# A change to a kernel

A Trainium2 kernel in Tile. Each change is traced through the code before it is run; then its result is given, and at the end why.

## The inputs

From the reference program:

~~~python
D_MODEL = 1024
BATCH = 1
SEQ = 2048
DEPTH = 1
N_MIXERS = 2
POOL_EXPAND = 2
D_POOL = POOL_EXPAND * D_MODEL
POOL_WINDOWS = (2, 4, 8, 16)
N_POOL_GROUPS = len(POOL_WINDOWS)
POOL_GROUP = D_POOL // N_POOL_GROUPS
HEAD_DIM = 64
N_HEADS = D_MODEL // HEAD_DIM
N_KV = 4
HPG = N_HEADS // N_KV
D_ATT = N_HEADS * HEAD_DIM
D_KV = N_KV * HEAD_DIM
N_BRANCH = 3
CMP_BLOCK = 32
CMP_STRIDE = 16
CMP_HIDDEN = 4 * HEAD_DIM
SEL_BLOCK = 64
SEL_TOPN = 8
WINDOW = 256
Q_BLOCK = 64
NSA_SPLITS = (D_ATT, D_KV, D_KV, D_KV, D_KV, D_KV, D_KV, D_ATT, N_BRANCH * N_HEADS)
NSA_VALUE_SLOTS = (2, 4, 6)
D_NSA_IN = sum(NSA_SPLITS)
N_POOL_LAYERS = (DEPTH + N_MIXERS - 1) // N_MIXERS
N_NSA_LAYERS = DEPTH // N_MIXERS
DN_ALPHA = (2.0 * DEPTH) ** 0.25
DN_BETA = (8.0 * DEPTH) ** -0.25
LN_EPS = 1e-5
NEG_INF = -1e30
FORCE_SCORE = 1e9
kernel_name = 'hybrid_pool_nsa_deepnorm'
_drawn_inputs = setup_inputs
def setup_inputs(seed: int = 0) -> dict:
    key = jax.random.key(seed)
    k = jax.random.split(key, 16)
    nA, nB = N_POOL_LAYERS, N_NSA_LAYERS
    def nrm(kk, shape, scale):
        return jax.random.normal(kk, shape, jnp.float32) * scale
    pool_col = jnp.asarray(np.concatenate([np.full(D_POOL, DN_BETA), np.ones(D_POOL)]), dtype=jnp.float32)
    nsa_col = jnp.asarray(np.concatenate([np.full(n, DN_BETA if s in NSA_VALUE_SLOTS else 1.0)
                                          for s, n in enumerate(NSA_SPLITS)]), dtype=jnp.float32)
    return {
        'x': nrm(k[0], (BATCH, SEQ, D_MODEL), 1.0),
        'ln_g': 1.0 + nrm(k[1], (DEPTH, D_MODEL), 0.02),
        'ln_b': nrm(k[2], (DEPTH, D_MODEL), 0.02),
        'pool_w_in': nrm(k[3], (nA, D_MODEL, 2 * D_POOL), D_MODEL ** -0.5) * pool_col,
        'pool_w_grp': nrm(k[4], (nA, N_POOL_GROUPS, POOL_GROUP, POOL_GROUP), POOL_GROUP ** -0.5),
        'pool_scale': 1.0 + nrm(k[5], (nA, D_POOL), 0.02),
        'pool_w_out': nrm(k[6], (nA, D_POOL, D_MODEL), D_POOL ** -0.5 * DN_BETA),
        'nsa_w_in': nrm(k[7], (nB, D_MODEL, D_NSA_IN), D_MODEL ** -0.5) * nsa_col,
        'nsa_cmp_pos_k': nrm(k[8], (nB, CMP_BLOCK, HEAD_DIM), 0.02),
        'nsa_cmp_w1_k': nrm(k[9], (nB, CMP_BLOCK * HEAD_DIM, CMP_HIDDEN), (CMP_BLOCK * HEAD_DIM) ** -0.5),
        'nsa_cmp_w2_k': nrm(k[10], (nB, CMP_HIDDEN, HEAD_DIM), CMP_HIDDEN ** -0.5),
        'nsa_cmp_pos_v': nrm(k[11], (nB, CMP_BLOCK, HEAD_DIM), 0.02),
        'nsa_cmp_w1_v': nrm(k[12], (nB, CMP_BLOCK * HEAD_DIM, CMP_HIDDEN), (CMP_BLOCK * HEAD_DIM) ** -0.5),
        'nsa_cmp_w2_v': nrm(k[13], (nB, CMP_HIDDEN, HEAD_DIM), CMP_HIDDEN ** -0.5),
        'nsa_w_out': nrm(k[14], (nB, D_ATT, D_MODEL), D_ATT ** -0.5 * DN_BETA),
    }
def setup_inputs(seed=0):
    import zlib
    import numpy as np
    out = dict(_drawn_inputs(seed))
    spreads = {}
    factors = {'ln_b': 2.781, 'pool_scale': 8.0}
    for name, (base, spread) in spreads.items():
        noise = np.random.default_rng([zlib.crc32(name.encode()), seed]).standard_normal(out[name].shape)
        drawn = base * np.exp(spread * noise) if base else spread * noise
        out[name] = __import__('jax').numpy.asarray(drawn.astype(out[name].dtype))
    for name, factor in factors.items():
        out[name] = (out[name] * factor).astype(out[name].dtype)
    return out
~~~

## The kernel

This version passes the check below. Lines that stand in the diff are not repeated here, as marked.

~~~python
from contextlib import ExitStack
import concourse.bass as bass
import concourse.tile as tile
from concourse import mybir
from concourse._compat import with_exitstack
F32 = mybir.dt.float32
F32R = mybir.dt.float32r
AF = mybir.ActivationFunctionType
OP = mybir.AluOpType
P = 128
S = 2048
D = 1024
DP = 2048
NG = 4
GC = DP // NG
WINDOWS = (2, 4, 8, 16)
ALPHA = 2.0 ** 0.25
EPS = 1e-5
HS = S // 2
# ... lines 20 to 315 stand in the diff
    import concourse.bacc as bacc
# ... lines 317 to 323 stand in the diff
        "wuT": w_in[:, :DP].T,
        "wz": wz,
        "wg": np.asarray(inputs["pool_w_grp"])[0],
        "scale": np.asarray(inputs["pool_scale"])[0].reshape(NT, P).T,
        "wo": np.asarray(inputs["pool_w_out"])[0],
# ... lines 329 to 335 stand in the diff
        arrays[f"in_{name}"] = a
        args[name] = nc.dram_tensor(f"in_{name}", a.shape, mybir.dt.from_np(a.dtype), kind="ExternalInput").ap()
    out = nc.dram_tensor("out_y", _OUT, F32, kind="ExternalOutput").ap()
    with tile.TileContext(nc) as tc:
        pool_mixer_kernel(tc, **args, out=out.rearrange("b s d -> (b s) d"))
    r = run_bass_kernel_spmd(nc, [arrays], core_ids=[0])
    return r.results[0]["out_y"]
~~~

## The check

Each version is built for the chip and then run in the instruction-level simulator with its race detector on. The run must end, and the outputs must be finite and agree with the reference within bounds. A version can fail by a data race, a semaphore race, a deadlock, NaN or inf, wrong values, a read of memory that it has not written, or a refusal by the build. The simulator fills memory that was never written with NaN and refuses most reads of bytes that still belong to an earlier tile. Tile gives a tile its slot at its first write; tiles of one tag take their slots in the order in which the code first writes them, while other ready work may be reordered; a deadlock over slots is found when the kernel is built. The race detector takes semaphore waits and drains, with what follows from them, as order. Queue order serves between TensorE's matmuls and transposes, except in the row-tile case below; on another engine it does not order a compute instruction's write after an earlier compute instruction's read, whatever the distance. It also counts as data races, when nothing orders them, two engines on one PSUM bank and 32-partition quadrant, reads included; two matmuls from different row tiles of one tiling mode into one bank and quadrant; and two Pool instructions in which different Q7 cores both read or both write the same 16 partitions, the cores being counted from each operand's start partition. A wait on an engine's compute instruction covers its earlier compute instructions. Most reads of SBUF or PSUM bytes last written under another tensor's name are refused, padding included.

## Change 1, to the kernel above

~~~diff
--- before.py
+++ after.py
@@ -20,296 +20,567 @@
 KD = D // P
 KC = GC // P
 NT = DP // P
+NP = NT // 2
 MT = HS // P
 B = 512
 OFF = 16
 WARM = 19
+ORDER = (4, 5, 6, 7, 2, 3, 0, 1)
+W2 = 5
+RAW = 3
+BUDGET = 4.2
+SCRATCH = 1024
+A_SLOT = (0, 1, 4, 3, 5, 6, 2)
+class Task:
+    def __init__(self, ready, due, cost, run):
+        self.ready, self.due, self.cost, self.run = ready, due, cost, run
 @with_exitstack
 def pool_mixer_kernel(ctx: ExitStack, tc, x, xT, wuT, wz, wg, scale, wo, ln_g, ln_b, out):
     nc = tc.nc
     const = ctx.enter_context(tc.tile_pool(name="const", bufs=1))
-    big = ctx.enter_context(tc.tile_pool(name="big", bufs=1))
-    xp = ctx.enter_context(tc.tile_pool(name="xp", bufs=KD))
-    st = ctx.enter_context(tc.tile_pool(name="st", bufs=6))
-    wk = ctx.enter_context(tc.tile_pool(name="wk", bufs=8))
+    xp = ctx.enter_context(tc.tile_pool(name="xp", bufs=KD // 2))
+    wp = ctx.enter_context(tc.tile_pool(name="wp", bufs=W2))
+    rp = ctx.enter_context(tc.tile_pool(name="rp", bufs=RAW))
+    zp = ctx.enter_context(tc.tile_pool(name="zp", bufs=2))
+    vp = ctx.enter_context(tc.tile_pool(name="vp", bufs=1))
+    np_ = ctx.enter_context(tc.tile_pool(name="np", bufs=2))
     sm = ctx.enter_context(tc.tile_pool(name="sm", bufs=4))
-    ps = ctx.enter_context(tc.tile_pool(name="ps", bufs=4, space=bass.MemoryType.PSUM))
+    ps = ctx.enter_context(tc.tile_pool(name="ps", bufs=8, space=bass.MemoryType.PSUM))
     dr = ctx.enter_context(tc.tile_pool(name="dr", bufs=1, space=bass.MemoryType.DRAM))
-    gw = [big.tile([P, KC, HS], F32, name=f"gw{g}") for g in range(NG)]
     halo = const.tile([P, NT, OFF], F32, name="halo")
     sc = const.tile([P, NT], F32, name="sc")
     inv = const.tile([P, OFF], F32, name="inv")
     mhalf = const.tile([P, 1], F32, name="mhalf")
     gain = const.tile([P, D], F32, name="gain")
     shift = const.tile([P, D], F32, name="shift")
-    wp = [dr.tile([P, KC, HS], F32, name=f"wp{g}") for g in range(NG)]
+    wv_d = [dr.tile([P, 2, KD // 2, 2 * P], F32, name=f"wv{p}") for p in range(NP)]
+    ws_d = {(k, p): [dr.tile([P, 2, 2 if i < 3 else 1, B], F32, name=f"ws{k}{p}_{i}") for i in range(4)]
+            for p in range(NP) for k in "zv"}
+    g_d = [[dr.tile([P, 7, B], F32, name=f"g{h}_{p}") for p in range(NP)] for h in range(2)]
+    wo_d = [[dr.tile([P, 2, B], F32, name=f"wo{j}_{k}") for k in range(NP)] for j in range(7)]
+    t1_d = [dr.tile([P, B], F32, name=f"t1_{k}") for k in range(NP)]
+    t2_d = [dr.tile([P, B], F32, name=f"t2_{k}") for k in range(NP)]
     def f32(ap):
         return ap.bitcast(F32)
-    def load(src):
-        raw = st.tile([P, B], F32, name="raw")
-        nc.sync.dma_start(raw[:, :src.shape[1]], src)
-        return raw
-    def split(src, hi=None, lo=None):
-        if hi is None:
-            hi = st.tile([P, B], F32R, name="hi")
-            lo = st.tile([P, B], F32R, name="lo")
-            if len(src.shape) == 3:
-                a = src.shape[1]
-                h, l = (t.rearrange("p (a b) -> p a b", a=a) for t in (hi, lo))
-            else:
-                h, l = hi, lo
-        else:
-            h, l = hi, lo
-        nc.scalar.activation(h, src, AF.Copy)
-        nc.vector.tensor_sub(l, src, f32(h))
-        return hi, lo
+    def psum():
+        return ps.tile([P, B], F32, name="acc")
+    stores = []
+    taken = {"raw": 0, "w2": 0}
+    places = {"raw": RAW, "w2": W2}
+    def take(kind):
+        for t in [t for t in stores if t[2] is not None and t[2][0] == kind and t[2][1] <= taken[kind] - places[kind]]:
+            stores.remove(t)
+            t[1]()
+        taken[kind] += 1
+    def raw_tile():
+        take("raw")
+        return rp.tile([P, 4, B], F32, name="raw")
+    def w2_tile():
+        take("w2")
+        return wp.tile([P, 2, 2, B], F32R, name="w2")
+    def split(hi, lo, src):
+        nc.scalar.activation(hi, src, AF.Copy)
+        nc.vector.tensor_sub(lo, src, f32(hi))
     def mm3(o, a, b, first, last):
         (ah, al), (bh, bl) = a, b
-        nc.tensor.matmul(o, ah, bh, start=first, stop=False)
-        nc.tensor.matmul(o, ah, bl, start=False, stop=False)
-        nc.tensor.matmul(o, al, bh, start=False, stop=last)
-    def psum():
-        return ps.tile([P, 2, B], F32, name="acc")
-    xs = {}
-    def x_piece(h, i):
-        k, b = divmod(i, 2)
-        if b == 0:
-            xs[h, k] = (xp.tile([P, HS], F32R, name="xh"), xp.tile([P, HS], F32R, name="xl"))
-        s0 = h * HS + b * B
-        raw = load(xT[k * P:(k + 1) * P, s0:s0 + B])
-        split(raw, xs[h, k][0][:, b * B:(b + 1) * B], xs[h, k][1][:, b * B:(b + 1) * B])
-    units = []
+        nc.tensor.matmul(o, ah, bh, start=first, stop=False, skip_group_check=True)
+        nc.tensor.matmul(o, ah, bl, start=False, stop=False, skip_group_check=True)
+        nc.tensor.matmul(o, al, bh, start=False, stop=last, skip_group_check=True)
+    def sums(t, a11, a21, a12, a22):
+        def one():
+            nc.vector.scalar_tensor_tensor(t[:, 0], a21, -1.0, a22, op0=OP.mult, op1=OP.subtract)
+            nc.vector.scalar_tensor_tensor(t[:, 1], t[:, 0], -1.0, a11, op0=OP.mult, op1=OP.subtract)
+        def two():
+            nc.vector.tensor_sub(t[:, 2], a11, a21)
+            nc.vector.tensor_sub(t[:, 3], a12, t[:, 1])
+        return one, two
+    steps = []
+    jobs = []
+    queue = []
+    now = [-1]
+    written = set()
+    def step(run, reads=()):
+        steps.append((run, list(reads)))
+        return len(steps) - 1
+    class Part:
+        def __init__(self, first, last, cost, run, w2=True, ready=-1):
+            self.first, self.last, self.cost, self.run, self.w2, self.ready = first, last, cost, run, w2, ready
+    class Job:
+        def __init__(self, raws, load, parts, until=None, needs=()):
+            self.raws, self.load, self.parts, self.until, self.needs = raws, load, parts, until, needs
+            self.left, self.loaded = len(parts), False
+        def done(self):
+            return self.left == 0 and (self.until is None or now[0] >= self.until)
+    def store(f, late=2, kind=None):
+        stores.append((now[0] + late, f, (kind, taken[kind] - 1) if kind else None))
+    def later(ready, due, cost, run):
+        queue.append(Task(ready, due, cost, run))
     accs = {}
-    def fold_load(g, c):
-        r = g * GC + c * P
-        return [load(wg[g, c * P:(c + 1) * P, :])] + [
-            load(wuT[r:r + P, b * B:(b + 1) * B]) for b in range(2)]
-    def fold_prep(g, c, raws):
-        return [split(r) for r in raws]
-    def fold_run(g, c, parts):
-        if c == 0:
-            accs[g] = [psum() for _ in range(4)]
-        wgp = parts[0]
-        for m in range(KD):
-            wu = parts[1 + m // 4]
-            cols = slice((m % 4) * P, (m % 4 + 1) * P)
-            mm3(accs[g][m // 2][:, m % 2, :], (wu[0][:, cols], wu[1][:, cols]), wgp, c == 0, c == KC - 1)
-    def fold_post(g, c):
-        if c == KC - 1:
-            v = gw[g].rearrange("p c (k i) -> p c k i", i=P)
-            for q in range(4):
-                for j in range(2):
-                    src = accs[g][q][:, j, :].rearrange("p (c i) -> p c i", i=P)
-                    if j == 0:
-                        nc.scalar.activation(v[:, :, 2 * q + j, :], src, AF.Copy)
+    def fold(g, c):
+        me, w = {}, {}
+        def load():
+            r = g * GC + c * P
+            me["raw"] = raw = raw_tile()
+            nc.sync.dma_start(raw[:, 2], wg[g, c * P:(c + 1) * P, :])
+            for b in range(2):
+                nc.sync.dma_start(raw[:, b], wuT[r:r + P, b * B:(b + 1) * B])
+        def part0():
+            w["g"] = t = w2_tile()
+            split(t[:, 0, 0], t[:, 1, 0], me["raw"][:, 2])
+        def part1():
+            w["u"] = t = w2_tile()
+            for b in range(2):
+                split(t[:, 0, b], t[:, 1, b], me["raw"][:, b])
+        def run():
+            if c == 0:
+                accs[g] = [psum() for _ in range(KD)]
+            for m in range(KD):
+                cols = slice((m % 4) * P, (m % 4 + 1) * P)
+                mm3(accs[g][m], (w["u"][:, 0, m // 4, cols], w["u"][:, 1, m // 4, cols]),
+                    (w["g"][:, 0, 0], w["g"][:, 1, 0]), c == 0, c == KC - 1)
+        def evict():
+            for half in range(2):
+                e = zp.tile([P, 4, B], F32, name="z")
+                for k in range(4):
+                    if k % 2 == 0:
+                        nc.scalar.activation(e[:, k], accs[g][half * 4 + k], AF.Copy)
                     else:
-                        nc.vector.tensor_copy(v[:, :, 2 * q + j, :], src)
-            nc.scalar.dma_start(wp[g], gw[g])
-        x_piece(0, g * KC + c)
+                        nc.vector.tensor_copy(e[:, k], accs[g][half * 4 + k])
+                def out_(half=half, e=e):
+                    for q in range(2):
+                        nc.sync.dma_start(wv_d[2 * g + q][:, half], e[:, :, q * 2 * P:(q + 1) * 2 * P])
+                        written.add(("wv", 2 * g + q, half))
+                store(out_, 1)
+        s = step(run, [evict] if c == KC - 1 else [])
+        jobs.append(Job(1, load, [Part(s, s, 1, part0), Part(s, s, 2, part1)]))
+    xh, xl = {}, {}
+    def x_job(h, k, half, first, ready):
+        me = {}
+        Q = B // 2
+        cols = slice(half * Q, (half + 1) * Q)
+        def load():
+            me["raw"] = raw_tile().rearrange("p a (b c) -> p (a b) c", b=2)
+            for a in range(2):
+                kk = k + a * KD // 2
+                src = xT[kk * P:(kk + 1) * P, h * HS:(h + 1) * HS].rearrange("p (a b) -> p a b", a=2)
+                nc.sync.dma_start(me["raw"][:, 2 * a:2 * a + 2], src[:, :, cols])
+        def p0():
+            if half == 0:
+                xh[h, k] = xp.tile([P, 7, B], F32R, name="xh")
+                xl[h, k] = xp.tile([P, 7, B], F32R, name="xl")
+            raw = me["raw"]
+            me["sums"] = sums(raw[:, 4:8], raw[:, 0], raw[:, 1], raw[:, 2], raw[:, 3])
+            me["sums"][0]()
+        def p1():
+            me["sums"][1]()
+        def part(a, b, c):
+            return lambda: split(xh[h, k][:, a:a + c, cols], xl[h, k][:, a:a + c, cols], me["raw"][:, b:b + c])
+        fs = ((1.4, p0), (1.4, p1), (2.4, lambda: (part(0, 0, 1)(), part(1, 2, 2)())), (2, part(3, 4, 4)))
+        return Job(1, load, [Part(first, first, c, f, w2=False, ready=ready) for c, f in fs])
     zs = {}
-    def up_load(h, t, kind):
+    def up(h, p, kind):
+        me, w, acc = {}, {}, {}
+        base = len(steps)
+        def load0():
+            me["raw"] = raw = raw_tile()
+            me["t"] = raw_tile()
+            src = wz[p] if kind == "z" else wv_d[p].rearrange("p a k c -> p (a k c)")
+            nc.sync.dma_start(raw.rearrange("p a b -> p (a b)"), src)
+        def blocks():
+            r = me["raw"].rearrange("p a b -> p (a b)").rearrange("p (h k c i) -> p h k c i", h=2, k=4, c=2)
+            t = me["t"].rearrange("p a (k i) -> p a k i", i=P)
+            return r, t
+        def spill(i):
+            t, d = w[i], ws_d[kind, p][i]
+            store(lambda: nc.sync.dma_start(d, f32(t if i < 3 else t[:, :, 0:1])), kind="w2")
+        def view(i, part, n):
+            return w[i][:, part, 0:n].rearrange("p a (k i) -> p (a k) i", i=P)
+        def p0():
+            w[0] = w2_tile()
+            r = me["raw"].rearrange("p a b -> p (a b)").rearrange("p (k c i) -> p k c i", c=2, i=P)
+            split(view(0, 0, 2), view(0, 1, 2), r[:, :, 0, :])
+            spill(0)
+        def p1():
+            r, t = blocks()
+            nc.vector.tensor_sub(t[:, 1], r[:, 0, :, 0, :], r[:, 0, :, 1, :])
+            nc.vector.tensor_add(t[:, 0], r[:, 1, :, 1, :], t[:, 1])
+        def p2():
+            w[1] = w2_tile()
+            split(w[1][:, 0], w[1][:, 1], me["t"][:, 0:2])
+            spill(1)
+        def p3():
+            r, t = blocks()
+            nc.vector.tensor_sub(t[:, 2], r[:, 1, :, 1, :], r[:, 0, :, 1, :])
+            nc.vector.tensor_sub(t[:, 3], r[:, 1, :, 0, :], t[:, 0])
+        def p4():
+            w[2] = w2_tile()
+            split(w[2][:, 0], w[2][:, 1], me["t"][:, 2:4])
+            spill(2)
+        def p5():
+            w[3] = w2_tile()
+            r, t = blocks()
+            split(view(3, 0, 1), view(3, 1, 1), r[:, 1, :, 1, :])
+            spill(3)
+        used = ((base, base + 1), (base + 2, base + 3), (base + 4, base + 6), (base + 5, base + 5))
+        if h == 0:
+            jobs.append(Job(2, load0, [Part(*used[0], 2, p0), Part(*used[1], 2, p1, w2=False), Part(*used[1], 2, p2),
+                                       Part(*used[2], 2, p3, w2=False), Part(*used[2], 2, p4), Part(*used[3], 1, p5)],
+                            needs=[("wv", p, a) for a in range(2) if kind == "v"]))
+        else:
+            def fetch(i):
+                def f():
+                    w[i] = w2_tile()
+                    nc.sync.dma_start(f32(w[i] if i < 3 else w[i][:, :, 0:1]), ws_d[kind, p][i])
+                return f
+            jobs.append(Job(0, None, [Part(*used[i], 0, fetch(i)) for i in range(4)]))
+        where = ((0, 0), (0, 1), (1, 0), (1, 1), (2, 0), (3, 0), (2, 1))
+        banks = "YZYWYWY"
+        def dest(c, half):
+            if kind == "z":
+                return me["c"][:, c, half * B:(half + 1) * B]
+            return me["c"][:, c, OFF + half * B:OFF + (half + 1) * B]
+        def product(j):
+            def run():
+                b = banks[j]
+                new = b not in acc
+                if new:
+                    acc[b] = psum()
+                i, n = where[j]
+                for k in range(4):
+                    cols = slice(k * P, (k + 1) * P)
+                    mm3(acc[b], (w[i][:, 0, n, cols], w[i][:, 1, n, cols]),
+                        (xh[h, k][:, A_SLOT[j]], xl[h, k][:, A_SLOT[j]]), new and k == 0, k == 3)
+            return run
+        def copy(o, a, func=AF.Copy):
+            return lambda: nc.scalar.activation(o(), a(), func)
+        def add(o, a):
+            return lambda: nc.vector.tensor_add(o(), o(), a())
+        def open_():
+            if kind == "z":
+                zs[p] = me["c"] = zp.tile([P, 2, HS], F32, name="z")
+            else:
+                me["c"] = vp.tile([P, 2, OFF + HS], F32, name="v")
+                if h == 0:
+                    nc.gpsimd.memset(me["c"][:, :, :OFF], 0.0)
+                else:
+                    nc.gpsimd.tensor_copy(me["c"][:, :, :OFF], halo[:, 2 * p:2 * p + 2, :])
+        fin = AF.Silu if kind == "z" else AF.Copy
+        reads = [
+            [open_, copy(lambda: dest(0, 0), lambda: acc["Y"])],
+            [add(lambda: dest(0, 0), lambda: acc["Z"])],
+            [copy(lambda: dest(1, 0), lambda: acc["Y"])],
+            [copy(lambda: dest(1, 1), lambda: acc["W"])],
+            [copy(lambda: dest(0, 1), lambda: acc["Y"]), add(lambda: dest(1, 1), lambda: dest(0, 1))],
+            [add(lambda: dest(1, 0), lambda: acc["W"])],
+            [copy(lambda: dest(0, 1), lambda: acc["Y"], fin)],
+        ]
         if kind == "z":
-            return [load(wz[t, :, b * B:(b + 1) * B]) for b in range(2)]
-        g, c = divmod(t, KC)
+            reads[2].append(copy(lambda: dest(0, 0), lambda: dest(0, 0), fin))
+            reads[6].append(lambda: nc.scalar.activation(me["c"][:, 1], me["c"][:, 1], fin))
+        for j in range(7):
+            step(product(j), reads[j])
+        if kind == "z":
+            return
+        end = base + 6
+        g = p // 2
+        win = WINDOWS[g]
+        state = {}
+        def add_shift(c, d):
+            def f():
+                v = me["c"][:, c]
+                s = state.get(c, v)
+                lo = OFF - (win - 2 * d)
+                n = np_.tile([P, OFF + HS], F32, name="n")
+                nc.vector.tensor_add(n[:, lo:], s[:, lo:], s[:, lo - d:OFF + HS - d])
+                state[c] = n
+            return f
+        def mean(c):
+            def f():
+                s, v = state[c], me["c"][:, c]
+                if h == 0:
+                    nc.vector.scalar_tensor_tensor(s[:, OFF:OFF + win - 1], s[:, OFF:OFF + win - 1], float(win),
+                                                   inv[:, :win - 1], op0=OP.mult, op1=OP.mult)
+                nc.vector.scalar_tensor_tensor(s[:, OFF:], s[:, OFF:], 1.0 / win, v[:, OFF:],
+                                               op0=OP.mult, op1=OP.subtract)
+            return f
+        def gate(c):
+            def f():
+                t = 2 * p + c
+                z = zs[p][:, c]
+                nc.vector.scalar_tensor_tensor(z, state[c][:, OFF:], sc[:, t:t + 1], z, op0=OP.mult, op1=OP.mult)
+            return f
+        due = end + 13
         if h == 0:
-            return [gw[g][:, c, b * B:(b + 1) * B] for b in range(2)]
-        return [load(wp[g][:, c, b * B:(b + 1) * B]) for b in range(2)]
-    def up_prep(h, t, kind, raws):
-        return [split(r) for r in raws]
-    def up_run(h, t, kind, parts):
-        accs[h, t, kind] = acc = psum()
-        for k in range(KD):
-            wh, wl = (w[:, (k % 4) * P:(k % 4 + 1) * P] for w in parts[k // 4])
-            xh, xl = xs[h, k]
-            cols = [slice(b * B, (b + 1) * B) for b in range(2)]
-            for b in range(2):
-                nc.tensor.matmul(acc[:, b, :], wh, xh[:, cols[b]], start=k == 0, stop=False)
-                nc.tensor.matmul(acc[:, b, :], wh, xl[:, cols[b]], start=False, stop=False)
-            for b in range(2):
-                nc.tensor.matmul(acc[:, b, :], wl, xh[:, cols[b]], start=False, stop=k == KD - 1)
-    def up_post(h, t, kind):
-        acc = accs.pop((h, t, kind)).rearrange("p a b -> p (a b)")
-        if kind == "z":
-            zs[t] = wk.tile([P, OFF + HS], F32, name="wk")
-            nc.scalar.activation(zs[t][:, :HS], acc, AF.Silu)
-            return
-        g, c = divmod(t, KC)
-        w = WINDOWS[g]
-        v = wk.tile([P, OFF + HS], F32, name="wk")
-        if h == 0:
-            nc.gpsimd.memset(v[:, :OFF], 0.0)
-        else:
-            nc.gpsimd.tensor_copy(v[:, :OFF], halo[:, t, :])
-        nc.scalar.activation(v[:, OFF:], acc, AF.Copy)
-        if h == 0:
-            nc.gpsimd.tensor_copy(halo[:, t, :], v[:, HS:])
-        s, d = v, 1
-        while d < w:
-            lo = OFF - (w - 2 * d)
-            n = wk.tile([P, OFF + HS], F32, name="wk")
-            nc.vector.tensor_add(n[:, lo:], s[:, lo:], s[:, lo - d:OFF + HS - d])
-            s, d = n, 2 * d
-        if h == 0:
-            nc.vector.scalar_tensor_tensor(s[:, OFF:OFF + w - 1], s[:, OFF:OFF + w - 1], float(w),
-                                           inv[:, :w - 1], op0=OP.mult, op1=OP.mult)
-        nc.vector.scalar_tensor_tensor(s[:, OFF:], s[:, OFF:], 1.0 / w, v[:, OFF:], op0=OP.mult, op1=OP.subtract)
-        nc.vector.scalar_tensor_tensor(gw[g][:, c, :], s[:, OFF:], sc[:, t:t + 1], zs.pop(t)[:, :HS],
-                                       op0=OP.mult, op1=OP.mult)
-    rs, stats = {}, {}
-    def down_load(h, n, k):
-        return load(wo[k * P:(k + 1) * P, n * B:(n + 1) * B])
-    def down_prep(h, n, k, raw):
-        g, c = divmod(k, KC)
-        return [split(raw)] + [split(gw[g][:, c, b * B:(b + 1) * B]) for b in range(2)]
-    def down_run(h, n, k, parts):
-        if k == 0:
-            accs[h, n] = [psum() for _ in range(MT // 2)]
-        for m in range(MT):
-            gp = parts[1 + m // 4]
-            cols = slice((m % 4) * P, (m % 4 + 1) * P)
-            mm3(accs[h, n][m // 2][:, m % 2, :], (gp[0][:, cols], gp[1][:, cols]), parts[0], k == 0, k == NT - 1)
-    later = []
-    def residual(h, m, c0, c1, acc, slot, slots=2, via_act=False):
-        if slot == 0:
-            rs[m] = wk.tile([P, OFF + HS], F32, name="wk")
-            stats[m] = sm.tile([P, slots, 6], F32, name="stats", bufs=MT)
-        row = h * HS + m * P
-        r = rs[m][:, c0:c1]
-        def fetch():
-            return load(x[row:row + P, c0:c1])[:, :c1 - c0]
-        def rest(xr):
-            if xr is not None:
-                nc.vector.scalar_tensor_tensor(r, xr, ALPHA, r, op0=OP.mult, op1=OP.add)
-            nc.vector.bn_stats(stats[m][:, slot, :], r)
-        if via_act:
-            nc.scalar.activation(r, acc, AF.Copy)
-        else:
-            nc.vector.scalar_tensor_tensor(r, fetch(), ALPHA, acc, op0=OP.mult, op1=OP.add)
-        return [fetch if via_act else lambda: None, rest]
-    def norm(h, m, pieces=1):
-        mv = sm.tile([P, 2], F32, name="mv")
-        rstd = sm.tile([P, 1], F32, name="rstd")
-        nc.vector.bn_aggr(mv, stats[m].rearrange("p a b -> p (a b)"))
-        nc.vector.tensor_scalar_add(rstd, mv[:, 1:2], EPS)
-        nc.gpsimd.tensor_tensor(rstd, rstd, mhalf, op=OP.pow)
-        r = rs.pop(m)
-        row = h * HS + m * P
-        eng = nc.sync if h == 1 else nc.gpsimd
-        for i in range(pieces):
-            cols = slice(i * D // pieces, (i + 1) * D // pieces)
-            nc.vector.scalar_tensor_tensor(r[:, cols], r[:, cols], mv[:, 0:1], gain[:, cols],
-                                           op0=OP.subtract, op1=OP.mult)
-            nc.vector.scalar_tensor_tensor(r[:, cols], r[:, cols], rstd, shift[:, cols], op0=OP.mult, op1=OP.add)
-            eng.dma_start(out[row:row + P, cols], r[:, cols])
-    def down_post(h, n, k):
-        if h == 0 and n == 0:
-            x_piece(1, k)
-        if h == 1 and n == 0:
-            wo_piece(k)
-        if k == NT - 1:
-            for m in range(MT):
-                later.append(residual(h, m, n * B, (n + 1) * B, accs[h, n][m // 2][:, m % 2, :], n, 3 if h == 1 and m == MT - 1 else 2,
-                                      via_act=m % 2 == 1))
-            if n == 1:
-                later.extend([lambda: None, lambda _, m=m: norm(h, m)] for m in range(MT))
-    wos = {}
-    def wo_piece(k):
-        if k % 2 == 0:
-            wos[k // 2] = (xp.tile([P, HS], F32R, name="xh"), xp.tile([P, HS], F32R, name="xl"))
-        cols = slice((k % 2) * B, (k % 2 + 1) * B)
-        hi, lo = wos[k // 2]
-        split(load(wo[k * P:(k + 1) * P, B:]), hi[:, cols], lo[:, cols])
-    def last_prep(m, g):
-        return split(gw[g][:, :, m * P:(m + 1) * P])
-    held = []
-    def last_run(m, g, part):
-        if g == 0:
-            accs[m, 0], accs[m, 1] = psum(), None
-        final = m == MT - 1
-        if not final:
-            last_mm(m, g, part, 0, B)
-            return
-        held.append(part)
-        if g == NG - 1:
-            finish(m - 1)
-            accs[m, 1] = psum()
-            for b in range(2):
-                for gg in range(NG):
-                    last_mm(m, gg, held[gg], b * B // 2, (b + 1) * B // 2, b)
-                if b == 0:
-                    later.append(residual(1, m, B, B + B // 2, accs[m, 0][:, 0, :B // 2], 1, 3))
-                    flush(len(later))
-    def last_mm(m, g, part, c0, c1, b=0):
-        for c in range(KC):
-            k = g * KC + c
-            cols = slice(c * P, (c + 1) * P)
-            o = (k % 2) * B
-            hi, lo = wos[k // 2]
-            mm3(accs[m, b][:, 0, :c1 - c0], (part[0][:, cols], part[1][:, cols]),
-                (hi[:, o + c0:o + c1], lo[:, o + c0:o + c1]), k == 0, k == NT - 1)
-    def finish(m):
-        residual(1, m, B, D, accs[m, 0][:, 0, :], 1)[1](None)
-        norm(1, m)
-    def last_post(m, g):
-        if g < NG - 1:
-            return
-        if m < MT - 2:
-            finish(m)
-        elif m == MT - 1:
-            residual(1, m, B + B // 2, D, accs[m, 1][:, 0, :B // 2], 2)[1](None)
-            norm(1, m, 4)
-    fetched = []
-    def flush(count):
-        for _ in range(min(count, len(later))):
-            if not fetched:
-                fetched.append(later[0][0]())
-            run = later.pop(0)[1]
-            if later:
-                fetched.append(later[0][0]())
-            run(fetched.pop(0))
-    nothing = lambda *a: None
+            later(end, due, 0, lambda: nc.gpsimd.tensor_copy(halo[:, 2 * p:2 * p + 2, :], me["c"][:, :, HS:]))
+        for c in range(2):
+            d = 1
+            while d < win:
+                later(end, due, 2, add_shift(c, d))
+                d *= 2
+            later(end, due, 2, mean(c))
+            later(end, due, 2, gate(c))
+        def sum_(i):
+            def f():
+                z = zs[p]
+                t = me["c"].rearrange("p a b -> p (a b)")[:, :4 * B].rearrange("p (a b) -> p a b", a=4)
+                if i == 0:
+                    me["sums"] = sums(t, z[:, 0, :B], z[:, 0, B:], z[:, 1, :B], z[:, 1, B:])
+                me["sums"][i]()
+                if i == 1:
+                    def out_():
+                        nc.sync.dma_start(g_d[h][p][:, 0], z[:, 0, :B])
+                        nc.sync.dma_start(g_d[h][p][:, 1:3], z[:, 1].rearrange("p (a b) -> p a b", a=2))
+                        nc.sync.dma_start(g_d[h][p][:, 3:7], t)
+                        written.add(("g", h, p))
+                    store(out_, 1)
+            return f
+        later(end, due, 2, sum_(0))
+        later(end, due, 2, sum_(1))
+    rows, stats, held = {}, {}, {}
+    def down(h):
+        Y, Z = [], []
+        xr = {}
+        def operands(j, k, s, own=None):
+            me = {}
+            w = {}
+            even, odd = (wo[(2 * k + a) * P:(2 * k + a + 1) * P, :] for a in range(2))
+            def load():
+                me["raw"] = raw = raw_tile()
+                nc.sync.dma_start(raw[:, 0], g_d[h][k][:, A_SLOT[j]])
+                if h == 1:
+                    return
+                one, two = slice(0, B), slice(B, D)
+                first = (even[:, one], odd[:, one], odd[:, two], t1_d[k], odd[:, two], odd[:, two], odd[:, one])[j]
+                nc.sync.dma_start(raw[:, 1], first)
+                if j == 2:
+                    nc.sync.dma_start(raw[:, 2:4], even.rearrange("p (a b) -> p a b", a=2))
+                elif j == 4:
+                    nc.sync.dma_start(raw[:, 2], even[:, two])
+                elif j == 6:
+                    nc.sync.dma_start(raw[:, 2], t2_d[k])
+            def sum_():
+                raw = me["raw"]
+                if j == 2:
+                    nc.vector.tensor_sub(raw[:, 2], raw[:, 2], raw[:, 3])
+                    nc.vector.tensor_add(raw[:, 1], raw[:, 1], raw[:, 2])
+                    nc.sync.dma_start(t1_d[k], raw[:, 2])
+                    nc.sync.dma_start(t2_d[k], raw[:, 1])
+                    written.add(("t", k))
+                else:
+                    nc.vector.tensor_sub(raw[:, 1], raw[:, 1], raw[:, 2])
+            def part():
+                if own is None:
+                    t = w2_tile()
+                    w["t"] = (t[:, 0], t[:, 1])
+                else:
+                    t = own()
+                    w["t"] = (t[:, 0:2], t[:, 2:4])
+                hi, lo = w["t"]
+                if h == 0:
+                    split(hi, lo, me["raw"][:, 0:2])
+                    store(lambda: nc.sync.dma_start(wo_d[j][k], f32(t[:, :, 1])), 1, "w2")
+                else:
+                    if own is None:
+                        nc.sync.dma_start(f32(t[:, :, 1]), wo_d[j][k])
+                    else:
+                        nc.sync.dma_start(f32(hi[:, 1]), wo_d[j][k][:, 0])
+                        nc.sync.dma_start(f32(lo[:, 1]), wo_d[j][k][:, 1])
+                    split(hi[:, 0], lo[:, 0], me["raw"][:, 0])
+            parts = []
+            if h == 0 and j in (2, 4, 6):
+                parts.append(Part(s, s, 2 if j == 2 else 1, sum_, w2=False))
+            parts.append(Part(s, s, 2 if h == 0 else 1, part, w2=own is None))
+            needs = [("g", h, k)] + [("t", k)] * (h == 0 and j in (3, 6))
+            jobs.append(Job(1, load, parts, needs=needs))
+            return w
+        def residual(j, until):
+            half, n = {0: (0, 0), 2: (0, 1), 3: (1, 1), 6: (1, 0)}[j]
+            def f():
+                xr[j] = t = raw_tile()
+                r0 = h * HS + half * B
+                nc.sync.dma_start(t, x[r0:r0 + B, n * B:(n + 1) * B].rearrange("(m p) c -> p m c", p=P))
+            return Job(1, f, [], until)
+        def row(half, m):
+            if (h, half, m) not in rows:
+                if half == 0:
+                    if m % 2 == 0:
+                        held["z"] = zp.tile([P, 2, HS], F32, name="z")
+                    rows[h, half, m] = held["z"][:, m % 2]
+                elif m < 2:
+                    if m == 0:
+                        held["v"] = vp.tile([P, 2, OFF + HS], F32, name="v")
+                    rows[h, half, m] = held["v"][:, m, :HS]
+                else:
+                    rows[h, half, m] = np_.tile([P, OFF + HS], F32, name="n")[:, :HS]
+                stats[h, half, m] = sm.tile([P, 2, 6], F32, name="stats", bufs=8)
+            return rows[h, half, m]
+        def read(j, ms=range(4)):
+            half, n = ((0, 0), (0, 0), (0, 1), (1, 1), (1, 1), (0, 1), (1, 0))[j]
+            bank = (Y, Z, Y, Z, Y, Z, Y)[j]
+            def f():
+                for m in ms:
+                    r = row(half, m)[:, n * B:(n + 1) * B]
+                    if j in xr:
+                        nc.vector.scalar_tensor_tensor(r, xr[j][:, m], ALPHA, bank[m], op0=OP.mult, op1=OP.add)
+                    else:
+                        nc.vector.tensor_add(r, r, bank[m])
+                    if j in (1, 4, 5, 6):
+                        nc.vector.bn_stats(stats[h, half, m][:, n, :], r)
+            return f
+        def norm(half, m, pieces=1):
+            def f():
+                mv = sm.tile([P, 2], F32, name="mv")
+                rstd = sm.tile([P, 1], F32, name="rstd")
+                nc.vector.bn_aggr(mv, stats[h, half, m].rearrange("p a b -> p (a b)"))
+                nc.vector.tensor_scalar_add(rstd, mv[:, 1:2], EPS)
+                nc.gpsimd.tensor_tensor(rstd, rstd, mhalf, op=OP.pow)
+                r = rows[h, half, m]
+                r0 = h * HS + half * B + m * P
+                for i in range(pieces):
+                    cols = slice(i * D // pieces, (i + 1) * D // pieces)
+                    nc.vector.scalar_tensor_tensor(r[:, cols], r[:, cols], mv[:, 0:1], gain[:, cols],
+                                                   op0=OP.subtract, op1=OP.mult)
+                    nc.vector.scalar_tensor_tensor(r[:, cols], r[:, cols], rstd, shift[:, cols],
+                                                   op0=OP.mult, op1=OP.add)
+                    if pieces > 1:
+                        nc.sync.dma_start(out[r0:r0 + P, cols], r[:, cols])
+                if pieces == 1:
+                    store(lambda: nc.sync.dma_start(out[r0:r0 + P, :], r), 1)
+            return f
+        def spare(i):
+            def f():
+                return (xp.tile([P, 7, B], F32R, name="xh") if i % 2 == 0 else xp.tile([P, 7, B], F32R, name="xl"))
+            return f
+        for j in range(7):
+            new = j < 2
+            bank = (Y, Z, Y, Z, Y, Z, Y)[j]
+            start = j in (0, 1, 3)
+            by_rows = h == 1 and j == 6
+            ops = [None] * NP
+            base = len(steps)
+            for k in range(NP):
+                if k == NP - 2 and j in (0, 2, 3, 6):
+                    jobs.append(residual(j, base + (3 if by_rows else NP - 1)))
+                ops[k] = operands(j, ORDER[k], base if by_rows else base + k, spare(k) if by_rows else None)
+            def mm(k, m, ops=ops, bank=bank, start=start):
+                hi, lo = ops[k]["t"]
+                cols = slice(m * P, (m + 1) * P)
+                mm3(bank[m], (hi[:, 0, cols], lo[:, 0, cols]), (hi[:, 1], lo[:, 1]), start and k == 0, k == NP - 1)
+            def run(k, new=new, bank=bank, mm=mm):
+                def f():
+                    if new and k == 0:
+                        bank.extend(psum() for _ in range(4))
+                    for m in range(4):
+                        mm(k, m)
+                return f
+            if by_rows:
+                for m in range(4):
+                    def run_row(m=m, mm=mm):
+                        for k in range(NP):
+                            mm(k, m)
+                    last = m == 3
+                    step(run_row, [read(j, [m])] + [norm(1, m, 4 if last else 1)])
+            else:
+                for k in range(NP):
+                    step(run(k), [read(j)] if k == NP - 1 else [])
+            end = len(steps) - 1
+            if j == 5:
+                for m in range(4):
+                    later(end, end + 9, 6, norm(0, m))
+            if j == 6 and not by_rows:
+                for m in range(4):
+                    later(end, end + 10, 6, norm(1, m))
     for g in range(NG):
         for c in range(KC):
-            units.append((fold_load, fold_prep, fold_run, fold_post, (g, c)))
+            fold(g, c)
+            i = g * KC + c
+            if i % 2 == 0:
+                jobs.append(x_job(0, i // 4, i // 2 % 2, NG * KC, -1))
     for h in range(2):
-        for t in range(NT):
+        for p in ORDER:
             for kind in "zv":
-                units.append((up_load, up_prep, up_run, up_post, (h, t, kind)))
-        for n in range(2 - h):
-            for k in range(NT):
-                units.append((down_load, down_prep, down_run, down_post, (h, n, k)))
-    for m in range(MT):
-        for g in range(NG):
-            units.append((nothing, lambda m, g, raw: last_prep(m, g), last_run, last_post, (m, g)))
+                up(h, p, kind)
+        n, free = len(jobs), len(steps) - 1
+        down(h)
+        if h == 0:
+            for i in range(8):
+                jobs.insert(n + 5 + 7 * i, x_job(1, i // 2, i % 2, len(steps), free))
     def constants():
         nc.gpsimd.iota(inv, pattern=[[1, OFF]], base=1, channel_multiplier=0, allow_small_or_imprecise_dtypes=True)
         nc.vector.reciprocal(inv, inv)
         nc.vector.memset(mhalf, -0.5)
-        nc.gpsimd.dma_start(sc, scale)
+        nc.sync.dma_start(sc, scale)
+        nc.sync.dma_start(gain, ln_g.to_broadcast([P, D]))
+        nc.sync.dma_start(shift, ln_b.to_broadcast([P, D]))
     warm = const.tile([P, 2 * P], mybir.dt.bfloat16, name="warm")
     nc.vector.memset(warm, 0.0)
     acc = psum()
     for i in range(WARM):
-        nc.tensor.matmul(acc[:, 0, :2 * P], warm[:, :P], warm, start=True, stop=True)
-    raws, parts = {}, {}
-    n = len(units)
-    for i in range(-2, n):
-        if i + 2 < n:
-            u = units[i + 2]
-            raws[i + 2] = u[0](*u[4])
-        if 0 <= i + 1 < n:
-            u = units[i + 1]
-            parts[i + 1] = u[1](*u[4], raws.pop(i + 1))
-        if i >= 0:
-            u = units[i]
-            u[2](*u[4], parts.pop(i))
-            flush(1)
-            u[3](*u[4])
-        if i == 1:
+        nc.tensor.matmul(acc[:, :2 * P], warm[:, :P], warm, start=True, stop=True)
+    parts = [(j, q) for j in jobs for q in j.parts]
+    owners = [j for j in jobs for _ in range(j.raws)]
+    users = [q for j, q in parts if q.w2]
+    need = len(steps)
+    for j, q in reversed(parts):
+        q.need = need = min(need, q.first)
+    at = {"load": 0, "part": 0}
+    def load():
+        while at["load"] < len(jobs):
+            j = jobs[at["load"]]
+            if not written.issuperset(j.needs) or not all(o.done() for o in owners[:max(0, taken["raw"] + j.raws - RAW)]):
+                return
+            if j.load is not None:
+                j.load()
+            j.loaded = True
+            at["load"] += 1
+    def next_part():
+        if at["part"] == len(parts):
+            return None
+        j, q = parts[at["part"]]
+        old = taken["w2"] - W2
+        if not j.loaded or q.ready > now[0] or (q.w2 and old >= 0 and users[old].last > now[0]):
+            return None
+        return q
+    def run_part():
+        j, q = parts[at["part"]]
+        q.run()
+        j.left -= 1
+        at["part"] += 1
+        load()
+        return q.cost
+    load()
+    while (q := next_part()) and q.need <= 1:
+        run_part()
+    for s, (run, reads) in enumerate(steps):
+        now[0] = s
+        run()
+        for f in reads:
+            f()
+        if s == 1:
             constants()
-        if i == NG * KC:
-            nc.sync.dma_start(gain, ln_g.to_broadcast([P, D]))
-            nc.sync.dma_start(shift, ln_b.to_broadcast([P, D]))
+        for t in [t for t in stores if t[0] <= s]:
+            stores.remove(t)
+            t[1]()
+        load()
+        budget = BUDGET * (2 if s < NG * KC or s >= len(steps) - 4 else 1)
+        while True:
+            q = next_part()
+            tasks = sorted((t for t in queue if t.ready <= s), key=lambda t: t.due)
+            t = tasks[0] if tasks else None
+            must_q = q is not None and q.need <= s + 1
+            if not must_q and (t is None or t.due > s + 1) and budget <= 0:
+                break
+            if q is not None and (must_q or t is None or q.need - 4 <= t.due - 8):
+                budget -= run_part()
+            elif t is not None:
+                queue.remove(t)
+                t.run()
+                budget -= t.cost
+            else:
+                break
+    for t in stores:
+        t[1]()
+    assert not queue and at["part"] == len(parts) and at["load"] == len(jobs)
 _OUT = (1, S, D)
 def kernel(**inputs):
     import numpy as np
@@ -317,7 +588,7 @@
     from concourse.bass_utils import run_bass_kernel_spmd
     x = np.asarray(inputs["x"])[0]
     w_in = np.asarray(inputs["pool_w_in"])[0]
-    wz = w_in[:, DP:].reshape(KD, P, NT, P).transpose(2, 1, 0, 3).reshape(NT, P, KD * P)
+    wz = w_in[:, DP:].reshape(KD, P, NP, 2 * P).transpose(2, 1, 0, 3).reshape(NP, P, KD * 2 * P)
     host = {
         "x": x,
         "xT": x.T,
@@ -329,7 +600,7 @@
         "ln_g": np.asarray(inputs["ln_g"])[0:1],
         "ln_b": np.asarray(inputs["ln_b"])[0:1],
     }
-    nc = bacc.Bacc("TRN2", target_bir_lowering=False, num_devices=1)
+    nc = bacc.Bacc("TRN2", target_bir_lowering=False, num_devices=1, dynamic_dma_scratch_size=SCRATCH)
     arrays, args = {}, {}
     for name, a in host.items():
         a = np.ascontiguousarray(a)
~~~

### Trace

1. Hunks in order.
- Constants: `NP`, `ORDER`, `W2`, `RAW`, `BUDGET`, `SCRATCH`, `A_SLOT` and class `Task` are new.
- Pools are redrawn: `xp` 4 slots per tag with [P,7,B] tiles, `wp` 5, `rp` 3, `zp` 2, `vp` 1, `np` 2, and `ps` 8 one-bank tiles. DRAM scratch `wv_d`, `ws_d`, `g_d`, `wo_d`, `t1_d`, `t2_d` is added.
- The body becomes seven-product block multiplies (`up`, `down`), delayed stores, parts and tasks.
- The load of `sc` moves to `nc.sync`; those of `gain` and `shift`, already there, move into `constants`. Host `wz` is packed per pair. DMA scratch shrinks to 1024 bytes.

2. Space in SBUF, bytes per partition.
- xp is 2·4·14336 = 114688, wp 5·8192 = 40960, rp 24576, zp 16384, vp 8320, np 2·4160 = 8320. Sum 213248.
- const: halo 1024, gain and shift 8192, warm 512, sc and inv 64 each, mhalf 32, giving 9888. sm is at most 128+128+8·64 = 768. Total 223904.
- The Trainium skill's SBUF page gives 224 KiB active, 229376, less the descriptor scratch. The scratch is now 1024, so about 228,200 remain and about 4,300 are spare. No `nc.gpsimd.dma_start` is left to need a bigger ring.
- PSUM: 8 tiles of 2 KiB are exactly 8 banks.

3. Is the x side right? `raw[:,0..3]` holds (K0,seq0), (K0,seq1), (K1,seq0), (K1,seq1), that is A11, A21, A12, A22, as passed to `sums`. Results: t0=-(A21+A22)=-S1, t1=S2, t2=A11-A21=S3, t3=A12-S2=S4. Slots are 0 A11, 1 A12, 2 A22, 3..6 -S1,S2,S3,S4. `A_SLOT=(0,1,4,3,5,6,2)` picks A11, A12, S2, -S1, S3, S4, A22.

4. Is the weight side right? `w[0]` holds B11 and B21. `p1` gives t1=B11-B12=-T1, t0=B22-T1=T2. `p3` gives t2=B22-B12=T3, t3=B21-T2=-T4. `w[3]` is B22. `where` picks B11, B21, T2, -T1, T3, B22, -T4. Bank Y gathers P1, P6, P7, -P4; Z P2; W P5, P3.
- Reads: dest(0,0)=P1+P2. dest(1,0)=P1+P6, then +P5+P3. dest(1,1)=P5+(P1+P6+P7). dest(0,1) is finally P1+P6+P7-P4. These are the Winograd forms for C11, C12, C22, C21, with chan as first index and seq half as second.
- Silu falls on dest(0,0) after its add, on dest(0,1) at j=6, and on row 1 once both halves are final.

5. Accumulation bits. Each bank starts with `new and k == 0`. Later products use start=False onto set bits in their own bank, so no other group clears them. ScalarE reads between products, and the skill's PSUM page allows a synchronised read mid-group. Tile orders any two engines on the bank of one tile.

6. Down. B11 is even/one, B12 even/two, B21 odd/one, B22 odd/two. At j=2, raw2=B11-B12=-T1 goes to `t1_d`, raw1=B22+raw2=T2 to `t2_d`. j=3 loads -T1, j=4 B22-B12, j=6 B21-T2. Z restarts at j=3 after its j=1 read. The half/n table adds P2 to (0,0), U3 to (1,1), Z (P5+P3) to (0,1), and j=6 completes (1,0). `residual` uses the same pairs, so x is added once to each quarter. Stats come at j=1,4,5,6, each when its quarter is final.

7. Fold layout: `accs[g][m]` is D-tile m by 512 channels. Eviction sends columns of pair 2g+q to `wv_d[2g+q][:, half]`, matching (h k c i). Host `wz` is [NP, P, KD·2P], same order.

8. Do w2 places collide with delayed stores? `take` flushes stores whose index is at most taken-5 before a sixth tile, and `users[old].last > now` holds a part until the product using the old tile has been written. First trip: indices 0..4 are free. Index 5 waits for user 0. Closed.

9. Raw order: an up job takes raw then t, and t is first written in `p1`. The next load with raws=2 needs the up job done. A raws=1 operand may load ahead of t, but then exactly three are live, and the fourth needs the up job's parts. No cycle.

10. vp has one slot. Old v tasks are due at end+13, but the next v opens at end+8. Does old work remain? Widest window 16: 12 tasks plus two sums, cost 28. Parts with priority cost at most 13. Cost-2 items give 6 per step, so 48 fit in end..end+7. Even a late accessor would be ready work that may be reordered, and depends on nothing in the new v. No deadlock.

11. zp at the seam: step 15 evicts g=3 into two z tiles with stores due at 16, while step 16 reads open a new z before those stores are written in the code. The new first write waits for the old tile's release. The DMA depends only on finished copies and is ready on sync. It can run first, so the slot frees.

12. Last pair into down(0). k=7 needs `("g",0,1)`. Pair 1 has window 2: 8 tasks, cost 16. At end, x-job parts (7.2) take precedence. Tasks then run from end+2, and `sum_(1)` lands near end+5. The store is due a step later, about end+6, and then k=7 loads, needed at end+8. Closed with two steps of slack. The residual holds its raw until end+8, and j=1,k=0 loads in that step and is forced by `must_q`.

13. The v tile is reused as scratch for `sums`: flat 0..2047 covers c0's halo columns 1024..1039. The halo copy is queued first, so Tile sees read before write, and both means are also earlier. `n` tiles are read only from the `lo` they were written at. `w[3]` spills only `[:, :, 0:1]`.

14. Last steps, h=1 j=6: operands go to xh/xl tiles, 4+4 slots, whose last readers are the ups of h=1. norm(0) tasks, 4 of cost 6, run two per step under the doubled budget, so queue is empty by the second row step and the closing assert holds. Each stats tag holds 8 tiles, one round per half.

15. Legality: `fetch` and the h=1 operand DMA fill F32R tiles through an F32 view. The bits were rounded when `split` made them and no cast occurs, so HWDGE is allowed. Whether the builder demands an engine-made F32R operand, the Trainium skill does not say. DVE reads of PSUM use one PSUM input each. `pow`, iota and halo copies on Pool touch only SBUF.

16. Weighing: algebra, slots, timing of loads and space all close. The riskiest new access is the DMA-filled F32R operand, closed as to values by `nc.sync.dma_start(f32(w[i] ...), ws_d[kind, p][i])`, a byte-exact return of what `spill` stored. The next is the space margin of about 4,300 bytes. The forecast is that the version should pass, with a build refusal as the main alternative.

Verdict before the run: it passes the check (chance of passing: 80 in 100).

### Result

The version passed the check. It also gave the right result on a Trainium2 chip.

## Why change 1 passed

A near version produced NaN or inf:

~~~text
NonfiniteError: g0_7_169 has 65536 nan elements, 100%
~~~

From that version to this one (the hunks that bear on the fault; 3 others are left out):

~~~diff
--- before.py
+++ after.py
@@ -26,4 +26,5 @@
 OFF = 16
 WARM = 19
+ORDER = (4, 5, 6, 7, 2, 3, 0, 1)
 W2 = 5
 RAW = 3
@@ -98,4 +99,5 @@
     queue = []
     now = [-1]
+    written = set()
     def step(run, reads=()):
         steps.append((run, list(reads)))
@@ -105,6 +107,6 @@
             self.first, self.last, self.cost, self.run, self.w2, self.ready = first, last, cost, run, w2, ready
     class Job:
-        def __init__(self, raws, load, parts, until=None):
-            self.raws, self.load, self.parts, self.until = raws, load, parts, until
+        def __init__(self, raws, load, parts, until=None, needs=()):
+            self.raws, self.load, self.parts, self.until, self.needs = raws, load, parts, until, needs
             self.left, self.loaded = len(parts), False
         def done(self):
@@ -328,4 +332,5 @@
                         nc.sync.dma_start(g_d[h][p][:, 1:3], z[:, 1].rearrange("p (a b) -> p a b", a=2))
                         nc.sync.dma_start(g_d[h][p][:, 3:7], t)
+                        written.add(("g", h, p))
                     store(out_, 1)
             return f
@@ -384,5 +391,6 @@
                 parts.append(Part(s, s, 2 if j == 2 else 1, sum_, w2=False))
             parts.append(Part(s, s, 2 if h == 0 else 1, part, w2=own is None))
-            jobs.append(Job(1, load, parts))
+            needs = [("g", h, k)] + [("t", k)] * (h == 0 and j in (3, 6))
+            jobs.append(Job(1, load, parts, needs=needs))
             return w
         def residual(j, until):
@@ -454,5 +462,5 @@
                 if k == NP - 2 and j in (0, 2, 3, 6):
                     jobs.append(residual(j, base + (3 if by_rows else NP - 1)))
-                ops[k] = operands(j, k, base if by_rows else base + k, spare(k) if by_rows else None)
+                ops[k] = operands(j, ORDER[k], base if by_rows else base + k, spare(k) if by_rows else None)
             def mm(k, m, ops=ops, bank=bank, start=start):
                 hi, lo = ops[k]["t"]
@@ -490,5 +498,5 @@
                 jobs.append(x_job(0, i // 4, i // 2 % 2, NG * KC, -1))
     for h in range(2):
-        for p in range(NP):
+        for p in ORDER:
             for kind in "zv":
                 up(h, p, kind)
@@ -520,5 +528,5 @@
         while at["load"] < len(jobs):
             j = jobs[at["load"]]
-            if not all(o.done() for o in owners[:max(0, taken["raw"] + j.raws - RAW)]):
+            if not written.issuperset(j.needs) or not all(o.done() for o in owners[:max(0, taken["raw"] + j.raws - RAW)]):
                 return
             if j.load is not None:
~~~

The easiest place to break is the hand-over from the gates to `down(0)`. `operands` loads `g_d[h][k]` as soon as a raw place is free, while the write to `g_d` sits in a queued `sum_` task and then in a delayed `store`. A load emitted before its store has no earlier writer to wait for. That rule follows from the dependency tracking, which looks back over accesses in code order.

The near version's message, `g0_7_169 has 65536 nan elements, 100%`, fits one `[P, B]` read (128·512) of pair 7's tile in half 0; the printed code reads `g_d` only in the load of `operands`. There pair 7 came last. Its window of 16 gives 14 tasks of cost 2, 28 in all, due only at `end + 13`, and operand parts with need up to `end + 9` went first.

Here `written.add(("g", h, p))` stands beside the stores, and `written.issuperset(j.needs)` holds the load until they are emitted, so Tile sees write before read. `ORDER` ends in pair 1, whose window of 2 gives 8 tasks of cost 16, so the held load still arrives before its product at `end + 8`. `ORDER[k]` also makes `down` take that pair last. Which half of the edit would suffice alone is not run.

The trace in hindsight. The forecast was right. Step 12 decided it: it found the wait on `("g",0,1)`, counted 8 tasks and cost 16 correctly, and placed the load ahead of `end + 8`. It did not say that the gate itself prevents a read of unwritten DRAM, and the closing step ranked the F32R operand and the space margin as riskier. The pass settles the doubt of step 15, whether a DMA from these DRAM scratch tiles may fill an F32R operand, and the space margin of step 2. The landing near `end + 5` in step 12 is an estimate, not run.

To carry over. When loads are prefetched and stores deferred in the emitting Python code, check for each scratch tile that the store is emitted before the load, and that the load so held still comes before its consumer.
